# A change to a kernel

A Trainium2 kernel in Tile for eight cores. Each change is traced through the code before it is run; then its result is given, and at the end why.

## The inputs

From the reference program:

~~~python
D_MODEL = 1024
BATCH = 1
SEQ = 512
DEPTH = 2
GRID_W = 64
CTX_LEN = 256
N_EVEN = (DEPTH + 1) // 2
N_ODD = DEPTH // 2
EPS = 1e-6
CHUNK = 128
D_A = D_MODEL
A_GROUPS = 8
A_GROUP_DIM = D_A // A_GROUPS
D_B = D_MODEL
HYENA_ORDER = 2
SHORT_CONV = 3
FILTER_EMB = 33
FILTER_BANDS = (FILTER_EMB - 1) // 2
FILTER_HIDDEN = 64
DECAY_TARGET = 1e-2
FAST_DECAY_PCT = 0.3
SLOW_DECAY_PCT = 1.5
MIN_DECAY = math.log(DECAY_TARGET) / SLOW_DECAY_PCT
MAX_DECAY = math.log(DECAY_TARGET) / FAST_DECAY_PCT
D_IN_EVEN = 2 * D_A + (HYENA_ORDER + 1) * D_B
HEAD_DIM = 128
N_HEADS = D_MODEL // HEAD_DIM
N_KV_HEADS = 2
GQA_GROUP = N_HEADS // N_KV_HEADS
Q_BLOCK = 128
ROPE_THETA = 10000.0
D_QKV = (N_HEADS + 2 * N_KV_HEADS) * HEAD_DIM
D_FF = ((8 * D_MODEL + 3 * 256 - 1) // (3 * 256)) * 256
kernel_name = 'hybrid_gmlp_hyena_gqa_prefix_dit'
_first_inputs = setup_float32
_narrow_inputs = setup_float32
~~~

The reference program's inputs, by name, type and shape, before any split over the cores:

~~~text
x: bfloat16 [1, 512, 1024]
c: bfloat16 [1, 1024]
ctx: bfloat16 [1, 256, 1024]
c_ctx: bfloat16 [1024]
mod_w: bfloat16 [2, 1024, 6144]
mod_b: bfloat16 [2, 6144]
norm1_g: bfloat16 [2, 1024]
norm2_g: bfloat16 [2, 1024]
ffn_w_gu: bfloat16 [2, 1024, 5632]
ffn_w_down: bfloat16 [2, 2816, 1024]
even_w_in: bfloat16 [1, 1024, 5120]
gmlp_ln_g: bfloat16 [1, 1024]
gmlp_ln_b: bfloat16 [1, 1024]
gmlp_w_s: bfloat16 [1, 8, 128, 128]
gmlp_b_s: bfloat16 [1, 8, 128]
hyena_conv_w: bfloat16 [1, 3, 3072]
hyena_conv_b: bfloat16 [1, 3072]
hyena_f_w1: bfloat16 [1, 33, 64]
hyena_f_b1: bfloat16 [1, 64]
hyena_f_w2: bfloat16 [1, 64, 64]
hyena_f_b2: bfloat16 [1, 64]
hyena_f_w3: bfloat16 [1, 64, 4096]
hyena_freq: bfloat16 [1, 2, 64]
hyena_skip: bfloat16 [1, 2, 1024]
even_w_out: bfloat16 [1, 2048, 1024]
attn_w_qkv: bfloat16 [1, 1024, 1536]
attn_q_g: bfloat16 [1, 128]
attn_k_g: bfloat16 [1, 128]
attn_w_o: bfloat16 [1, 1024, 1024]
final_g: bfloat16 [1024]
~~~

## The kernel

This version passes the check below. Parts that the changes do not touch are left out, as marked.

~~~python
import contextlib
import math
import numpy as np
import concourse.bass as bass
from concourse import mybir
from concourse.replica_groups import get_cc_xor_peer_info
from concourse.libnrt import PhysicalAddress, get_dma_mask_from_physical, logical_to_physical_core_id
F32 = mybir.dt.float32
BF16 = mybir.dt.bfloat16
F16 = mybir.dt.float16
I32 = mybir.dt.int32
ACTF = mybir.ActivationFunctionType
OP = mybir.AluOpType
AX = mybir.AxisListType
ALL = ("core_a", "core_b", "hbm")
GROUPS = [list(range(8))]
NL, NCX = 512, 256
NT = NL + NCX
FF = 2816
FH = FF // 2
NM = FH // 128
# ... lines 22 to 29 stand in the diff
        "gmlp_b_s": (None, ALL, None),
        "hyena_skip": (None, None, ALL),
        "ffn_w_down": (None, "hbm", None),
    }
def _tables():
    t = np.arange(512, dtype=np.float64)
# ... lines 36 to 49 left out
    dft = np.concatenate([kt(cos), kt(sin), kt(sf), kt(cf), si, sic], axis=1).astype(np.float16)
# ... lines 51 to 62 left out
    zf = np.concatenate([z1, z2, z3], axis=1)
# ... lines 64 to 67 left out
    dec = np.exp(-tl[:, None] * deltas[None, :])
    dec = dec.reshape(6, 128, 8, 128).transpose(2, 1, 0, 3).reshape(8, 128, 768).astype(np.float16)
# ... lines 70 to 79 left out
    ident = np.eye(128)
# ... lines 81 to 83 left out
def kernel(tc, ins, outs):
    nc = tc.nc
    dft_np, zf_np, dec_np, rope_np, misc_np = _tables()
    dft_d = nc.inline_tensor(dft_np, name="dftc")
    zf_d = nc.inline_tensor(zf_np, name="zfeat")
# ... lines 89 to 91 left out
    V, S, G, T, SP = nc.vector, nc.scalar, nc.gpsimd, nc.tensor, nc.sync
    with contextlib.ExitStack() as st:
        wp = st.enter_context(tc.sbuf_pool(name="wts", bufs=1))
        hys = st.enter_context(contextlib.ExitStack())
        hx = hys.enter_context(tc.sbuf_pool(name="hx", bufs=1))
        hy = hys.enter_context(tc.sbuf_pool(name="hy", bufs=1))
        tp = hys.enter_context(tc.sbuf_pool(name="tmp", bufs=1))
        ps = st.enter_context(tc.psum_pool(name="ps", bufs=1))
        def ptile(shape, dt, tag, bufs=None, name=None):
            return ps.tile(shape, dt, tag=tag, bufs=bufs, name=name or tag)
        def mmp(shape, dt=F32, name="mmp"):
            return ptile(shape, dt, "mm", 5, name)
        def tpp(shape, dt=BF16, name="tpp"):
            return ptile(shape, dt, "tp", 2, name)
        def smp(shape, dt=F32, name="smp"):
            return ptile(shape, dt, "sm", 1, name)
        def after(dma, event):
            info = mybir.DependencyInfo(mybir.DependencyClass.Sync, mybir.DependencyReason.DATA)
            tc.add_manual_dep(dma.ins, event.ins.name, info, reason="load window")
        def ld(event, out, in_):
            d = SP.dma_start(out=out, in_=in_)
            if event is not None:
                after(d, event)
        pid = SP.partition_id()
        misc = wp.tile([128, 384], F16, name="misc")
        Rc = wp.tile([16, 128], BF16, name="Rc")
        Rv1 = wp.tile([28, 128], BF16, name="Rv1")
        Rv2 = wp.tile([42, 128], BF16, name="Rv2")
# ... lines 120 to 150 stand in the diff
                in_=ins["hyena_f_w3"].rearrange("o h (a c) -> (o h) a c", a=4)[:, :, bass.ds(pid * 128, 128)],
            )
        SP.dma_start(
# ... lines 154 to 168 stand in the diff
        ldrow("sk", 2, ins["hyena_skip"][0])
        ldrow("lng", 1, ins["gmlp_ln_g"][:, :])
        ldrow("lnb", 1, ins["gmlp_ln_b"][:, :])
        ldrow("n2", 16, ins["norm2_g"].rearrange("l (k p) -> (l k) p", p=128))
        ldrow("fg", 8, ins["final_g"].rearrange("(k p) -> k p", p=128))
# ... lines 174 to 183 stand in the diff
        Sf = dft[:, 4096:5120].rearrange("p (k f) -> p k f", k=4)
        Cf = dft[:, 5120:6144].rearrange("p (k f) -> p k f", k=4)
        Si = dft[:, 6144:6656]
        Sic = dft[:, 6656:6912]
        wsn = hy.tile([128, 128], BF16, name="wsn")
        bsb = hy.tile([128, 128], BF16, name="bsb")
        guv = ins["ffn_w_gu"].rearrange("l (k p) (g f) -> l p k g f", p=128, g=2)
        hb_id = pid % 2
        def load_gu(l, g, t, event, h0=0, h1=4):
            for h in range(h0, h1):
                ld(event, t[:, 2 * h : 2 * h + 2], guv[l, :, 2 * h : 2 * h + 2, g, bass.ds(hb_id * FH, FH)])
# ... lines 195 to 201 stand in the diff
        V.tensor_copy(identb[:], ident)
        onesb = wp.tile([128, 128], BF16, name="onesb")
        V.memset(onesb[:], 1.0)
        onesf = wp.tile([128, 128], F32, name="onesf")
        V.memset(onesf[:], 1.0)
        epsc = wp.tile([128, 1], F32, name="epsc")
        V.memset(epsc[:], 1e-6)
        exb = wp.tile([128, 1], F32, name="exb")
        V.memset(exb[:], -20 * math.log(2.0))
# ... lines 211 to 275 stand in the diff
            T.matmul(sp_[:], lhsT=onesf[:], rhs=ab[:], start=True, stop=True)
            sinv = wp.tile([128, 2], F32, name=f"sinv{l}{which}")
            V.tensor_scalar(sinv[:], sp_[:], 1.0 / 1024.0, 1e-30, OP.mult, OP.max)
            ss = wp.tile([128, 2], F32, name=f"ss{l}{which}")
            V.reciprocal(ss[:], sinv[:])
            gv = gg[:].rearrange("p a k c -> p (a k) c")
# ... lines 282 to 453 stand in the diff
            for ti, tab in enumerate((Ct, St)):
                p = mmp([128, 4, 128], name="zp")
                for j in range(nj):
                    for t in range(nj):
                        w = ctab(tab, g, t, 128 * j, 128)
                        if ti == 1 and j == 0:
# ... lines 460 to 471 left out
            y = tp.tile([128, 2, 4, 128], BF16, tag="yy", bufs=2, name="yy")
            V.tensor_tensor(y[:, 0, 0:nj], pc[:, 0, 0:nj], pq[:, 0, 0:nj], OP.subtract)
            V.tensor_tensor(y[:, 1, 0:nj], pc[:, 1, 0:nj], pq[:, 1, 0:nj], OP.add)
            return y
        def itab(ti, g, j, lo, n):
            if ti == 1 and j == 0:
# ... lines 478 to 484 stand in the diff
        r1T = totok(r116, 2)
        z1T = hy.tile([128, 6, 128], BF16, name="z1T")
        g1T = hy.tile([128, 6, 128], BF16, name="g1T")
        for g in range(2):
            nj = NJ[g]
            y = spectrum(vbT, g, 0)
            p = mmp([128, 4, 128], name="yp")
            for t in range(nj):
                for i in range(2 * nj):
                    ti, j = divmod(i, nj)
                    T.matmul(p[:, t], lhsT=itab(ti, g, j, 128 * t, 128), rhs=y[:, ti, j], start=(i == 0), stop=(i == 2 * nj - 1))
            sl = slice(TOFF[g], TOFF[g] + nj)
# ... lines 497 to 528 left out
        for g, (a, b) in enumerate(SEG):
            n = b - a
            nj = NJ[g]
# ... lines 532 to 544 left out
        with tc.collective(replica_groups=GROUPS, shared_outs=[yall[:]], sems=2) as cc:
            inc = cc.remote_dma_broadcast_einops(yall[:, 0], ybuf[:, 0], remote_sem=cc.sems[0], rearrange="R p S f -> S p R f")
# ... lines 547 to 550 left out
            for g, (a, b) in enumerate(SEG):
                nj = NJ[g]
                n = b - a
                y = spectrum(z1T, g, 1)
                p = mmp([128, 512], name="y2p")
                for i in range(2 * nj):
# ... lines 557 to 563 stand in the diff
                    ybuf[:, 1, :, o0:o1],
                    tz[:, 0:n].rearrange("p (s t) -> p s t", s=8),
                    r2[:, a:b].rearrange("p (s t) -> p s t", s=8),
                    OP.add,
                )
# ... lines 569 to 579 stand in the diff
        tp = st.enter_context(tc.sbuf_pool(name="tmp2", bufs=2, reuse_waits="tile"))
# ... lines 581 to 587 stand in the diff
        wo = at.tile([128, 8, 1024], BF16, name="wo")
        SEGS = ((0, 64, 0), (64, 96, 1))
        class Norm:
            def __init__(self, l, which, segs):
                self.segs, self.w = segs, segs[-1][1]
# ... lines 593 to 611 left out
            def finish(self, dst, nextf):
                rs, w = self.rstd(), self.w
                warm(nextf, rs[0:1, 0:1])
                for eng, k0, k1 in ((V, 0, 4), (G, 4, 8)):
                    n = k1 - k0
                    eng.tensor_tensor(
                        self.xg[:, k0:k1, 0:w], self.xg[:, k0:k1, 0:w], rs[:, 0:w].unsqueeze(1).to_broadcast([128, n, w]), OP.mult
                    )
                    for a, b, c in self.segs:
                        eng.tensor_tensor(
                            dst[:, k0:k1, a:b], self.xg[:, k0:k1, a:b], self.sh[:, k0:k1, c : c + 1].to_broadcast([128, n, b - a]), OP.add
# ... lines 623 to 629 stand in the diff
            p = mmp([128, 96], name="op")
            for i in range(16):
                a, r = divmod(i, 8)
                T.matmul(p[:], lhsT=wout[:, a * 8 + r, 128 * m : 128 * m + 128], rhs=yall[:, a, r], start=(i == 0), stop=(i == 15))
            ev = gated_add(p, m, 0, 16, SEGS)
# ... lines 635 to 639 left out
        def root_of(arm):
            dst = logical_to_physical_core_id(arm.logical - arm.logical % 8, arm.node_id_4)
            return PhysicalAddress.from_phys(dst, node_id=arm.node_id_4), get_dma_mask_from_physical(int(arm) % 128, dst)
        def pair_send(cc, arm, dst, src, sem):
            peer = get_cc_xor_peer_info(arm.logical, 1, node_id_4=arm.node_id_4)
            cc.remote_dma(
                dst, src, remote_sem=sem, pid=peer.peer_pid, routing_id=peer.peer_routing_id, dma_engine_mask=peer.peer_dma_mask
            )
            return bin(peer.peer_dma_mask).count("1")
        def ffn(l, segs, norm, after_add, hook):
# ... lines 650 to 653 left out
            with tc.collective(replica_groups=GROUPS, shared_outs=[h2[:, 1]], sems=1, alternate_barrier_sems=True) as cc:
                for arm in tc.SwitchCoreId([mybir.EngineType.Pool], n=128):
                    n = pair_send(cc, arm, h2[:, 1], h2[:, 0], cc.sems[0])
                cc.wait_inc(cc.sems[0], n, acquire=[h2[:, 1]])
# ... lines 658 to 677 left out
            pb = at.tile([128, 8, w], BF16, tag="pb", name=f"pb{l}")
            rb = at.tile([128, 8, w], BF16, tag="rb", name=f"rb{l}")
            with tc.collective(replica_groups=GROUPS, shared_outs=[rb[:]], sems=2, alternate_barrier_sems=True) as cc:
                for m in range(8):
                    p = mmp([128, 2, w], name="dnp")
# ... lines 683 to 689 stand in the diff
                        n = pair_send(cc, arm, rb[:, 4 * h : 4 * h + 4], pb[:, 4 * h : 4 * h + 4], cc.sems[h])
                for h in range(2):
                    cc.wait_inc(cc.sems[h], n, acquire=[rb[:, 4 * h : 4 * h + 4]])
            for h in range(2):
                e = V.tensor_tensor(xT[:, 4 * h : 4 * h + 4, 0:w], xT[:, 4 * h : 4 * h + 4, 0:w], rb[:, 4 * h : 4 * h + 4], OP.add)
                after_add(4 * h, 4 * h + 4)
            return e
# ... lines 697 to 708 stand in the diff
                wov_ = ins["attn_w_o"].rearrange("o (k p) n -> p (o k) n", p=128)
                ld(ev, wo[:, 0:4], wov_[:, 0:4])
                ld(ev, wo[:, 4:8], wov_[:, 4:8])
            if mt == NM - 1:
                gate.append(wp.tile([128, 8, FH], BF16, tag="gu0", name="gate1"))
# ... lines 714 to 719 left out
        ev = ffn(0, SEGS, norm, feed1, hook0)
# ... lines 721 to 789 left out
        with tc.collective(replica_groups=GROUPS, shared_outs=[kall[:], vall[:]], sems=2) as cc:
            i1 = cc.remote_dma_broadcast_einops(vall[:], vsb[:], remote_sem=cc.sems[1], repeat="R p f -> S p R f")
            qk_norm_rope(kp, 2, 96, 1, kf, "k")
            i0 = cc.remote_dma_broadcast_einops(kall[:], kf[:].rearrange("p a t -> p (a t)"), remote_sem=cc.sems[0], repeat="R p f -> S p R f")
            qk_norm_rope(qp, 8, 64, 0, qf, "q")
            cc.wait_inc(cc.sems[0], i0, acquire=[kall[:]])
            cc.wait_inc(cc.sems[1], i1, acquire=[vall[:]])
# ... lines 797 to 821 left out
                dn.append(at.tile([128, NM, 1024], BF16, tag="dn", name="dn1"))
# ... lines 823 to 846 left out
        oall = wp.tile([64, 8, 2, 512], BF16, tag="wbig", name="oall")
# ... lines 848 to 879 left out
        for eng, k0, k1 in ((V, 0, 4), (G, 4, 8)):
# ... lines 881 to 887 left out
        with tc.collective(replica_groups=GROUPS, shared_outs=[oall[:]], sems=2, alternate_barrier_sems=True) as cc:
            for arm in tc.SwitchCoreId([mybir.EngineType.Pool], n=512):
                r = arm.logical % 8
                if r:
                    phys, mask = root_of(arm)
                    for h in range(2):
                        cc.remote_dma(
                            oall[:, r, h], osb[:, h], remote_sem=cc.sems[h], pid=phys.pnc, routing_id=phys.rid, dma_engine_mask=mask
                        )
                else:
                    cc.wait_entry_barrier(synchronizes=[])
# ... lines 899 to 902 left out
                    for h in range(2):
                        cc.wait_inc(cc.sems[h], n, acquire=[oall[:, :, h]])
# ... lines 905 to 908 left out
~~~

## The check

Each version is built for the chip and then run in the instruction-level simulator with its race detector on. The run must end, and the outputs must be finite and agree with the reference within bounds. A version can fail by a data race, a semaphore race, a deadlock, NaN or inf, wrong values, a read of memory that it has not written, or a refusal by the build. The simulator fills memory that was never written with NaN and refuses most reads of bytes that still belong to an earlier tile. Tile gives a tile its slot at its first write; tiles of one tag take their slots in the order in which the code first writes them, while other ready work may be reordered; a deadlock over slots is found when the kernel is built. The race detector takes semaphore waits and drains, with what follows from them, as order. Queue order serves between TensorE's matmuls and transposes, except in the row-tile case below; on another engine it does not order a compute instruction's write after an earlier compute instruction's read, whatever the distance. It also counts as data races, when nothing orders them, two engines on one PSUM bank and 32-partition quadrant, reads included; two matmuls from different row tiles of one tiling mode into one bank and quadrant; and two Pool instructions in which different Q7 cores both read or both write the same 16 partitions, the cores being counted from each operand's start partition. A wait on an engine's compute instruction covers its earlier compute instructions. Most reads of SBUF or PSUM bytes last written under another tensor's name are refused, padding included.

## Change 1, to the kernel above

~~~diff
--- before.py
+++ after.py
@@ -22,8 +22,6 @@
 MAGIC = 12582912.0
 def input_shard_spec():
     return {
-        "mod_w": (None, None, ALL),
-        "mod_b": (None, ALL),
         "gmlp_ln_g": (None, ALL),
         "gmlp_ln_b": (None, ALL),
         "gmlp_w_s": (None, ALL, None, None),
@@ -120,31 +118,37 @@
         Rf = hx.tile([4, 128], BF16, name="Rf")
         SP.dma_start(out=Rc[0:8, :], in_=ins["c"].rearrange("o (k p) -> (o k) p", p=128))
         S.dma_start(out=misc[:], in_=misc_d[:, :])
-        SP.dma_start(out=Rc[8:16, :], in_=ins["c_ctx"].rearrange("(k p) -> k p", p=128))
-        S.dma_start(out=Rv1[0:12, :], in_=ins["mod_b"].rearrange("l (q p) -> (l q) p", p=128))
+        S.dma_start(out=Rc[8:16, :], in_=ins["c_ctx"].rearrange("(k p) -> k p", p=128))
+        xo = hx.tile([96, 1024], BF16, name="xo")
+        SP.dma_start(out=xo[0:64, :], in_=ins["x"][0][bass.ds(pid * 64, 64), :])
+        SP.dma_start(out=xo[64:96, :], in_=ins["ctx"][0][bass.ds(pid * 32, 32), :])
+        mbv = ins["mod_b"]
         S.dma_start(out=Rv1[12:28, :], in_=ins["norm1_g"].rearrange("l (k p) -> (l k) p", p=128))
-        modw = [hy.tile([128, 8, 768], BF16, tag="M12", name="modw0")]
         mwv = ins["mod_w"].rearrange("l (k p) n -> l p k n", p=128)
-        xs = hy.tile([128, 6, 1024], BF16, tag="A12", name="xs")
-        xv = ins["x"].rearrange("o (t p) d -> p (o t) d", p=128)
-        cv = ins["ctx"].rearrange("o (t p) d -> p (o t) d", p=128)
+        modwa = hy.tile([128, 8, 256], BF16, tag="M12", name="modwa")
+        gate, up, dn = [], [], []
+        modwb = wp.tile([128, 8, 512], BF16, tag="gu0", name="modwb")
+        modw = [[modwa[:], modwb[:]]]
+        zf = hx.tile([33, 3, NT], BF16, name="zf")
         w1t = hx.tile([33, 64], BF16, name="w1t")
-        zf = hx.tile([33, 3, NT], BF16, name="zf")
-        S.dma_start(out=zf[:].rearrange("p a b -> p (a b)"), in_=zf_d[:, :])
+        w2b = hx.tile([128, 64], BF16, name="w2b")
         w3p = hx.tile([128, 2, 4, 128], BF16, name="w3p")
         G.memset(w3p[:], 0.0)
-        w2b = hx.tile([128, 64], BF16, name="w2b")
         dec = hx.tile([128, 6, 128], F16, name="dec")
-        SP.dma_start(out=xs[:, 0:2], in_=xv[:, 0:2])
+        win = wp.tile([128, 8, 5, 128], BF16, tag="W12", name="win")
+        wiv = ins["even_w_in"].rearrange("o (k p) (s c) -> p (o k) s c", p=128, s=5)
+        slots = [2, 3, 4, 0, 1]
+        SP.dma_start(out=modwa[:], in_=mwv[0, :, :, bass.ds(pid * 256, 256)])
+        S.dma_start(out=zf[:].rearrange("p a b -> p (a b)"), in_=zf_d[:, :])
         SP.dma_start(out=w1t[:], in_=ins["hyena_f_w1"][0])
         SP.dma_start(out=Rf[0:1, 0:64], in_=ins["hyena_f_b1"][:, :])
         SP.dma_start(out=Rf[1:2, 0:64], in_=ins["hyena_f_b2"][:, :])
         SP.dma_start(out=Rf[2:4, 0:64], in_=ins["hyena_freq"][0])
-        SP.dma_start(out=xs[:, 2:4], in_=xv[:, 2:4])
-        for i in range(2):
-            SP.dma_start(out=w2b[64 * i : 64 * i + 64, :], in_=ins["hyena_f_w2"][0])
-        SP.dma_start(out=xs[:, 4:6], in_=cv)
-        SP.dma_start(out=modw[0][:, :, 0:384], in_=mwv[0, :, :, 0:384])
+        for l in range(2):
+            SP.dma_start(out=Rv1[2 * l : 2 * l + 2, :], in_=mbv[l, bass.ds(pid * 256, 256)].rearrange("(q p) -> q p", p=128))
+            SP.dma_start(out=Rv1[4 + 4 * l : 8 + 4 * l, :], in_=mbv[l, bass.ds(pid * 512 + 2048, 512)].rearrange("(q p) -> q p", p=128))
+        for h in range(2):
+            SP.dma_start(out=w2b[64 * h : 64 * h + 64, :], in_=ins["hyena_f_w2"][0])
         for i in range(2):
             SP.dma_start(
                 out=w3p[64 * i : 64 * i + 64, i],
@@ -154,15 +158,16 @@
             out=dec[:].rearrange("p a b -> p (a b)"),
             in_=dec_d.rearrange("r p f -> (r p) f")[bass.ds(pid * 128, 128), :],
         )
-        SP.dma_start(out=modw[0][:, :, 384:768], in_=mwv[0, :, :, 384:768])
-        G.tensor_copy(Rf[:, 64:128], Rf[:, 0:64])
+        def load_win(ev, *which):
+            for i in which:
+                ld(ev, win[:, :, i], wiv[:, :, slots[i], bass.ds(pid * 128, 128)])
+        RV = {"modba": (1, 0), "modbb": (1, 4), "n1": (1, 12)}
         row = [0]
-        RV = {"modb": (1, 0), "n1": (1, 12)}
-        def ldrow(key, n, src, eng=SP):
+        def ldrow(key, n, src):
             a = row[0]
             row[0] += n
             RV[key] = (2, a)
-            eng.dma_start(out=Rv2[a : a + n, :], in_=src)
+            ld(None, Rv2[a : a + n, :], src)
         cwv = ins["hyena_conv_w"].rearrange("o k (t c) -> (o k t) c", t=3)
         ldrow("cw", 9, cwv[:, bass.ds(pid * 128, 128)])
         ldrow("cb", 3, ins["hyena_conv_b"].rearrange("o (t c) -> (o t) c", t=3)[:, bass.ds(pid * 128, 128)])
@@ -174,10 +179,8 @@
         ldrow("qg", 1, ins["attn_q_g"][:, :])
         ldrow("kg", 1, ins["attn_k_g"][:, :])
         assert row[0] == 42, row
-        win = wp.tile([128, 8, 5, 128], BF16, tag="W12", name="win")
-        wiv = ins["even_w_in"].rearrange("o (k p) (s c) -> p (o k) s c", p=128, s=5)
-        slots = [2, 3, 4, 0, 1]
-        xo = hx.tile([96, 1024], BF16, name="xo")
+        load_win(None, 0)
+        G.tensor_copy(Rf[:, 64:128], Rf[:, 0:64])
         dft = hy.tile([128, 4 * 512 * 2 + 4 * 256 * 2 + 512 + 256], F16, tag="A12", name="dft")
         Ct = dft[:, 0:2048].rearrange("p (k f) -> p k f", k=4)
         St = dft[:, 2048:4096].rearrange("p (k f) -> p k f", k=4)
@@ -195,7 +198,6 @@
         def load_dn(l, t, event, k0=0, k1=NM):
             v = ins["ffn_w_down"][l].rearrange("(k p) n -> p k n", p=128)
             ld(event, t[:, k0:k1], v[:, k0:k1])
-        gate, up, dn = [wp.tile([128, 8, FH], BF16, tag="gu0", name="gate0")], [], []
         ident = misc[:, 0:128]
         swap = misc[:, 128:256]
         identb = wp.tile([128, 128], BF16, name="identb")
@@ -211,65 +213,49 @@
         dummy = wp.tile([1, 8], F32, name="dummy")
         def warm(func, dep):
             S.activation(dummy[:, 0:1], dep, func, scale=0.0)
-        def nrsqrt(dst, src, scale, eps, shape):
+        def nrsqrt(dst, src, scale, eps, shape, its=2):
             a = tp.tile(shape, F32, tag="nra", name="nra")
             t = tp.tile(shape, F32, tag="nrt", name="nrt")
             V.tensor_scalar(a[:], src, scale, eps, OP.mult, OP.add)
             V.tensor_scalar(dst.bitcast(I32), a[:].bitcast(I32), 1, None, OP.logical_shift_right)
             V.tensor_scalar(dst.bitcast(I32), dst.bitcast(I32), -1, 0x5F3759DF, OP.mult, OP.add)
-            for _ in range(3):
+            for _ in range(its):
                 V.tensor_tensor(t[:], dst, dst, OP.mult)
                 V.scalar_tensor_tensor(t[:], t[:], -0.5, a[:], OP.mult, OP.mult)
                 V.scalar_tensor_tensor(dst, t[:], 1.5, dst, OP.add, OP.mult)
-        cT = tpp([128, 16], name="cT")
-        T.transpose(cT[:], Rc[:], identb[0:16, 0:16])
-        csil = wp.tile([128, 16], F32, name="csil")
-        S.activation(csil[:], cT[:], ACTF.Silu)
-        cm = wp.tile([128, 8, 4], BF16, name="cm")
-        chi = cm[:, :, 0:2].rearrange("p k c -> p c k")
-        clo = cm[:, :, 2:4].rearrange("p k c -> p c k")
-        csv = csil[:].rearrange("p (c k) -> p c k", c=2)
-        V.tensor_copy(chi, csv)
-        V.tensor_tensor(clo, csv, chi, OP.subtract)
-        fvp = tpp([128, 4], name="fvp")
-        T.transpose(fvp[:], Rf[:], identb[0:4, 0:4])
-        fv = hx.tile([128, 4], F32, name="fv")
-        V.tensor_copy(fv[:], fvp[:])
-        V.tensor_scalar(fv[:, 2:4], fv[:, 2:4], 1.0 / (2 * math.pi), None, OP.mult)
-        vp = tpp([128, 28], name="vp")
-        T.transpose(vp[:], Rv1[:], identb[0:28, 0:28])
-        vecs1 = wp.tile([128, 28], F32, name="vecs1")
-        V.tensor_copy(vecs1[:], vp[:])
         vecs2 = wp.tile([128, 42], F32, name="vecs2")
         def vec(key, i=0, n=1):
             w, a = RV[key]
             return (vecs1 if w == 1 else vecs2)[:, a + i : a + i + n]
-        modT = []
+        modT = {}
         NRM = {}
-        def mod_mm(l):
-            mp = smp([128, 6, 4], name=f"mp{l}")
-            for q in range(6):
+        def mod_mm(l, part):
+            n, key = ((2, "modba"), (4, "modbb"))[part]
+            w = modw[l][part]
+            mp = smp([128, n, 4], name=f"mp{l}{part}")
+            for q in range(n):
                 for k in range(8):
-                    T.matmul(mp[:, q], lhsT=modw[l][:, k, 128 * q : 128 * q + 128], rhs=cm[:, k], start=(k == 0), stop=(k == 7))
-            ml = wp.tile([128, 6, 2], F32, name=f"ml{l}")
-            b = vec("modb", 6 * l, 6).unsqueeze(2).to_broadcast([128, 6, 2])
-            mh = wp.tile([128, 6, 2], F32, name=f"mh{l}")
+                    T.matmul(mp[:, q], lhsT=w[:, k, 128 * q : 128 * q + 128], rhs=cm[:, k], start=(k == 0), stop=(k == 7))
+            ml = wp.tile([128, n, 2], F32, name=f"ml{l}{part}")
+            b = vec(key, n * l, n).unsqueeze(2).to_broadcast([128, n, 2])
+            mh = wp.tile([128, n, 2], F32, name=f"mh{l}{part}")
             V.tensor_tensor(mh[:], mp[:, :, 0:2], b, OP.add)
             V.tensor_tensor(ml[:], mp[:, :, 2:4], mh[:], OP.add)
-            mT = wp.tile([128, 8, 12], F32, name=f"modT{l}")
-            with tc.collective(replica_groups=GROUPS, shared_outs=[mT[:]], sems=1) as cc:
-                inc = cc.remote_dma_broadcast_einops(
-                    mT[:], ml[:].rearrange("p a b -> p (a b)"), remote_sem=cc.sems[0], repeat="R p f -> S p R f"
-                )
-                cc.wait_inc(cc.sems[0], inc, acquire=[mT[:]])
-            modT.append(mT[:].rearrange("p r (a c) -> p (r a) c", c=2))
+            mT = wp.tile([128, 8, 2 * n], F32, name=f"modT{l}{part}")
+            modT[l, part] = mT[:].rearrange("p r (a c) -> p (r a) c", c=2)
+            return mT, ml
+        def mod_send(cc, sem, mT, ml):
+            return cc.remote_dma_broadcast_einops(
+                mT[:], ml[:].rearrange("p a b -> p (a b)"), remote_sem=sem, repeat="R p f -> S p R f"
+            )
+        def md(l, j, n=1):
+            return modT[l, 0][:, j : j + n] if j < 16 else modT[l, 1][:, j - 16 : j - 16 + n]
         def mod_gain(l, which):
             key, jsh, jsc = (("n1", 0, 8), ("n2", 24, 32))[which]
-            m = modT[l]
             gg = wp.tile([128, 2, 8, 2], F32, name=f"gs{l}{which}")
             nb = vec(key, 8 * l, 8).unsqueeze(2).to_broadcast([128, 8, 2])
-            got = V.scalar_tensor_tensor(gg[:, 0], m[:, jsc : jsc + 8], 1.0, nb, OP.add, OP.mult)
-            V.tensor_copy(gg[:, 1], m[:, jsh : jsh + 8])
+            got = V.scalar_tensor_tensor(gg[:, 0], md(l, jsc, 8), 1.0, nb, OP.add, OP.mult)
+            V.tensor_copy(gg[:, 1], md(l, jsh, 8))
             ab = wp.tile([128, 2], F32, name=f"ab{l}{which}")
             V.tensor_reduce(ab[:], gg[:].rearrange("p a k c -> p c a k"), AX.XY, OP.add, apply_absolute_value=True)
             sp_ = smp([128, 2], name="sp")
@@ -282,172 +268,219 @@
             V.tensor_tensor(gv, gv, ss[:].unsqueeze(1).to_broadcast([128, 16, 2]), OP.mult)
             NRM[l, which] = (gg[:, 0], gg[:, 1], sinv, ss)
             return got
-        mod_mm(0)
-        ev = mod_gain(0, 0)
-        for i in (4, 0, 1, 2, 3):
-            ld(ev, win[:, :, i], wiv[:, :, slots[i], bass.ds(pid * 128, 128)])
-            if i == 4:
-                ld(ev, dft[:, 0:2048], dft_d[:, 0:2048])
-                ld(ev, dft[:, 2048:4096], dft_d[:, 2048:4096])
-                ld(ev, dft[:, 4096:], dft_d[:, 4096:])
-        ld(ev, wsn[:], ins["gmlp_w_s"][0, 0])
-        ld(ev, bsb[:], ins["gmlp_b_s"][0].to_broadcast([128, 128]))
-        ld(ev, xo[0:64, :], ins["x"][0][bass.ds(pid * 64, 64), :])
-        ld(ev, xo[64:96, :], ins["ctx"][0][bass.ds(pid * 32, 32), :])
-        GS0, SH0, INV0, _ = NRM[0, 0]
+        SEG = ((0, NL), (NL, NT))
+        hX = hy.tile([128, 8 * NT], F16, tag="X12", name="hX")
+        hTl = hX[:, 0:4096].rearrange("p (r k t) -> p r k t", r=8, k=8)
+        hTc = hX[:, 4096:6144].rearrange("p (r k t) -> p r k t", r=8, k=8)
+        hT = hy.tile([128, 8, NT], F16, name="hT")
+        own = hy.tile([128, 8, 64], F16, name="own")
+        ownc = hy.tile([128, 8, 32], F16, name="ownc")
         wout = wp.tile([128, 16, 1024], BF16, tag="wbig", name="wout")
         wov = ins["even_w_out"].rearrange("o (k p) n -> p (o k) n", p=128)
-        for i in range(4):
-            ld(ev, wout[:, 4 * i : 4 * i + 4], wov[:, 4 * i : 4 * i + 4])
-        ssx = wp.tile([128, 6], F32, name="ssx")
-        junk = hx.tile([128, 1024], BF16, name="junk")
-        junk2 = hx.tile([128, 1024], BF16, name="junk2")
-        for t in range(6):
-            if t % 2 == 0:
-                S.activation(junk[:], xs[:, t], ACTF.Square, accum_out=ssx[:, t : t + 1])
-            else:
-                V.scalar_tensor_tensor(junk2[:], xs[:, t], 1.0, xs[:, t], OP.mult, OP.mult, accum_out=ssx[:, t : t + 1])
-        rsx = wp.tile([128, 6], F32, name="rsx")
-        nrsqrt(rsx[:], ssx[:], 1.0 / 1024, 1e-6, [128, 6])
-        xn = hy.tile([128, 6, 1024], F16, tag="X12", name="xn")
-        for t in range(6):
-            V.tensor_scalar(xn[:, t], xs[:, t], rsx[:, t : t + 1], None, OP.mult)
-        w1p = hx.tile([33, 2, 128], BF16, name="w1p")
-        G.memset(w1p[:], 0.0)
-        G.tensor_copy(w1p[:, 0, 0:64], w1t[:])
-        G.tensor_copy(w1p[:, 1, 64:128], w1t[:])
-        w2f = hx.tile([128, 128], F32, name="w2f")
-        G.memset(w2f[:], 0.0)
-        G.tensor_copy(w2f[0:64, 0:64], w2b[0:64, :])
-        G.tensor_copy(w2f[64:128, 64:128], w2b[64:128, :])
-        def sin_layer(dst, mms, i):
-            p = mmp([128, 384], name="sinp")
-            for n, (lhsT, rhs) in enumerate(mms):
-                T.matmul(p[:], lhsT=lhsT, rhs=rhs, start=(n == 0), stop=(n == len(mms) - 1))
-            arg = hx.tile([128, 384], F32, tag="sarg", name="sarg")
-            V.tensor_scalar(arg[:], p[:], fv[:, i : i + 1], fv[:, 2 + i : 3 + i], OP.add, OP.mult)
-            kk = hx.tile([128, 384], F32, tag="skk", name="skk")
-            V.tensor_scalar(kk[:], arg[:], MAGIC, None, OP.add)
-            V.scalar_tensor_tensor(kk[:], kk[:], MAGIC, arg[:], OP.subtract, OP.subtract)
-            S.activation(dst[:], kk[:], ACTF.Sin, scale=-6.283185)
-        hid1 = hx.tile([128, 384], F32, name="hid1")
-        sin_layer(hid1, [(w1p[:, h], zf[:, i, 384 * h : 384 * h + 384]) for h in range(2) for i in range(3)], 0)
-        hid2 = hx.tile([128, 384], F16, name="hid2")
-        sin_layer(hid2, [(w2f[:], hid1[:])], 1)
-        hd = hx.tile([128, 6, 4, 128], BF16, tag="hd", name="hd")
-        lp = [None, None]
-        invn = hy.tile([128, 2, 256], F32, name="invn")
-        for t in range(6):
-            p = mmp([128, 4, 128], name="hp")
-            T.matmul(p[:], lhsT=hid2[:, 128 * (t % 3) : 128 * (t % 3) + 128], rhs=w3p[:, t // 3], start=True, stop=True)
-            V.tensor_tensor(hd[:, t], p[:], dec[:, t].unsqueeze(1).to_broadcast([128, 4, 128]), OP.mult)
-            if t in (0, 4):
-                V.memset(hd[0:1, t, 2:4], 0.0)
-            habs = hx.tile([128, 4, 128], BF16, tag="habs", bufs=2, name="habs")
-            S.activation(habs[:], hd[:, t], ACTF.Abs)
-            g = 0 if t < 4 else 1
-            if t in (0, 4):
-                lp[g] = mmp([128, 512], name="l1p")
-            T.matmul(lp[g][:], lhsT=onesb[:], rhs=habs[:], start=(t in (0, 4)), stop=(t in (3, 5)))
-            if t in (3, 5):
-                l1 = tp.tile([128, 256], F32, tag="l1", name="l1")
-                S.copy(l1[:], lp[g][:, 0:256])
-                V.tensor_tensor(l1[:], l1[:], lp[g][:, 256:512], OP.add)
-                V.reciprocal(invn[:, g], l1[:])
-        hT = hy.tile([128, 8, NT], F16, name="hT")
-        SEG = ((0, NL), (NL, NT))
-        for k in range(8):
-            xp = tpp([128, NT], F16, name="xp")
-            for t in range(6):
-                T.transpose(xp[:, 128 * t : 128 * t + 128], xn[:, t, 128 * k : 128 * k + 128], ident)
-            for c, (a, b) in enumerate(SEG):
-                if k % 2:
-                    V.tensor_scalar(hT[:, k, a:b], xp[:, a:b], GS0[:, k, c : c + 1], SH0[:, k, c : c + 1], OP.mult, OP.add)
-                else:
-                    S.activation(hT[:, k, a:b], xp[:, a:b], ACTF.Identity, scale=GS0[:, k, c : c + 1], bias=SH0[:, k, c : c + 1])
         hsd = hx.tile([128, 2, 6, 256], BF16, tag="hsd", name="hsd")
         hs, hdf = hsd[:, 0], hsd[:, 1]
-        hf_ = hd[:, :, 0:2].rearrange("p t a c -> p t (a c)")
-        hb_ = hd[:, :, 2:4].rearrange("p t a c -> p t (a c)")
-        V.tensor_tensor(hs, hf_, hb_, OP.add)
-        V.tensor_tensor(hdf, hf_, hb_, OP.subtract)
+        with tc.manual_schedule(engines={mybir.EngineType.PE, mybir.EngineType.Activation, mybir.EngineType.DVE}):
+            cT = tpp([128, 16], name="cT")
+            T.transpose(cT[:], Rc[:], identb[0:16, 0:16])
+            csil = wp.tile([128, 16], F32, name="csil")
+            S.activation(csil[:], cT[:], ACTF.Silu)
+            cm = wp.tile([128, 8, 4], BF16, name="cm")
+            chi = cm[:, :, 0:2].rearrange("p k c -> p c k")
+            clo = cm[:, :, 2:4].rearrange("p k c -> p c k")
+            csv = csil[:].rearrange("p (c k) -> p c k", c=2)
+            V.tensor_copy(chi, csv)
+            V.tensor_tensor(clo, csv, chi, OP.subtract)
+            xj = hx.tile([96, 1024], BF16, tag="hd", name="xj")
+            ssx = hx.tile([96, 1], F32, name="ssx")
+            S.activation(xj[:], xo[:], ACTF.Square, accum_out=ssx[:])
+            rsx = hx.tile([96, 1], F32, name="rsx")
+            nrsqrt(rsx[:], ssx[:], 1.0 / 1024, 1e-6, [96, 1])
+            xn = hx.tile([96, 1024], F16, name="xn")
+            V.tensor_scalar(xn[:], xo[:], rsx[:], None, OP.mult)
+            vp = tpp([128, 28], name="vp")
+            T.transpose(vp[:], Rv1[:], identb[0:28, 0:28])
+            xnp = tpp([128, 8, 96], F16, name="xnp")
+            for k in range(8):
+                T.transpose(xnp[:, k], xn[:, 128 * k : 128 * k + 128], ident[0:96, 0:96])
+            S.copy(own[:], xnp[:, :, 0:64])
+            xsent = S.copy(ownc[:], xnp[:, :, 64:96])
+            vecs1 = wp.tile([128, 28], F32, name="vecs1")
+            V.tensor_copy(vecs1[:], vp[:])
+            mTa, mla = mod_mm(0, 0)
+            with tc.collective(replica_groups=GROUPS, shared_outs=[hTl, hTc, mTa[:]], sems=3) as cc:
+                im = mod_send(cc, cc.sems[2], mTa, mla)
+                il = cc.remote_dma_broadcast_einops(
+                    hX[:, 0:4096].rearrange("p (r f) -> p r f", r=8), own[:].rearrange("p k t -> p (k t)"), remote_sem=cc.sems[0], repeat="R p f -> S p R f"
+                )
+                ic = cc.remote_dma_broadcast_einops(
+                    hX[:, 4096:6144].rearrange("p (r f) -> p r f", r=8), ownc[:].rearrange("p k t -> p (k t)"), remote_sem=cc.sems[1], repeat="R p f -> S p R f"
+                )
+                cc.wait_inc(cc.sems[2], im, acquire=[mTa[:]])
+                cc.wait_inc(cc.sems[0], il, acquire=[hTl])
+                cc.wait_inc(cc.sems[1], ic, acquire=[hTc])
+            fvp = tpp([128, 4], name="fvp")
+            T.transpose(fvp[:], Rf[:], identb[0:4, 0:4])
+            fv = hx.tile([128, 4], F32, name="fv")
+            V.tensor_copy(fv[:], fvp[:])
+            V.tensor_scalar(fv[:, 2:4], fv[:, 2:4], 1.0 / (2 * math.pi), None, OP.mult)
+            w1p = hx.tile([33, 2, 128], BF16, name="w1p")
+            G.memset(w1p[:], 0.0)
+            G.tensor_copy(w1p[:, 0, 0:64], w1t[:])
+            G.tensor_copy(w1p[:, 1, 64:128], w1t[:])
+            w2f = hx.tile([128, 128], F32, name="w2f")
+            G.memset(w2f[:], 0.0)
+            G.tensor_copy(w2f[0:64, 0:64], w2b[0:64, :])
+            G.tensor_copy(w2f[64:128, 64:128], w2b[64:128, :])
+            def sin_layer(dst, mms, i):
+                p = mmp([128, 384], name="sinp")
+                for n, (lhsT, rhs) in enumerate(mms):
+                    T.matmul(p[:], lhsT=lhsT, rhs=rhs, start=(n == 0), stop=(n == len(mms) - 1))
+                arg = hx.tile([128, 384], F32, tag="sarg", name="sarg")
+                V.tensor_scalar(arg[:], p[:], fv[:, i : i + 1], fv[:, 2 + i : 3 + i], OP.add, OP.mult)
+                kk = hx.tile([128, 384], F32, tag="skk", name="skk")
+                V.tensor_scalar(kk[:], arg[:], MAGIC, None, OP.add)
+                V.scalar_tensor_tensor(kk[:], kk[:], MAGIC, arg[:], OP.subtract, OP.subtract)
+                S.activation(dst[:], kk[:], ACTF.Sin, scale=-6.283185)
+            hid1 = hx.tile([128, 384], F32, name="hid1")
+            sin_layer(hid1, [(w1p[:, h], zf[:, i, 384 * h : 384 * h + 384]) for h in range(2) for i in range(3)], 0)
+            ev = mod_gain(0, 0)
+            GS0, SH0, INV0, _ = NRM[0, 0]
+            load_win(ev, 4, 1)
+            ld(ev, dft[:, 0:2048], dft_d[:, 0:2048])
+            ld(ev, dft[:, 2048:4096], dft_d[:, 2048:4096])
+            ld(ev, dft[:, 4096:], dft_d[:, 4096:])
+            ld(ev, modwb[:], mwv[0, :, :, bass.ds(pid * 512 + 2048, 512)])
+            load_win(ev, 2, 3)
+            ld(ev, wsn[:], ins["gmlp_w_s"][0, 0])
+            ld(ev, bsb[:], ins["gmlp_b_s"][0].to_broadcast([128, 128]))
+            for k in range(8):
+                V.tensor_scalar(
+                    hT[:, k, 0:NL].rearrange("p (r t) -> p r t", r=8), hTl[:, :, k], GS0[:, k, 0:1], SH0[:, k, 0:1], OP.mult, OP.add
+                )
+                S.activation(
+                    hT[:, k, NL:NT].rearrange("p (r t) -> p r t", r=8), hTc[:, :, k], ACTF.Identity, scale=GS0[:, k, 1:2], bias=SH0[:, k, 1:2]
+                )
+            hid2 = hx.tile([128, 384], F16, name="hid2")
+            sin_layer(hid2, [(w2f[:], hid1[:])], 1)
+            vp2 = tpp([128, 42], name="vp2")
+            T.transpose(vp2[:], Rv2[:], identb[0:42, 0:42])
+            V.tensor_copy(vecs2[:], vp2[:])
+            cwe = wp.tile([128, 9, 2], F32, name="cwe")
+            V.tensor_tensor(cwe[:], vec("cw", 0, 9).unsqueeze(2).to_broadcast([128, 9, 2]), INV0[:].unsqueeze(1).to_broadcast([128, 9, 2]), OP.mult)
+            hb = []
+            hbt = hy.tile([128, 3, NT], F32, tag="M12", name="hbt")
+            m4 = hy.tile([128, 4, NT], F32, tag="X12", name="m4")
+            r1, r2, sg, uT = m4[:, 0], m4[:, 1], m4[:, 2], m4[:, 3]
+            v16 = hx.tile([128, 3, NT], BF16, tag="hd", name="v16")
+            vb16, x116, r116 = v16[:, 0], v16[:, 1], v16[:, 2]
+            tT = hx.tile([128, 3, 6, 128], BF16, name="tT")
+            def totok(src, i, scales=None):
+                d = tT[:, i]
+                p = tpp([128, 6, 128], name="ttp")
+                for t in range(6):
+                    T.transpose(p[:, t], src[:, 128 * t : 128 * t + 128], identb[:])
+                if scales is None:
+                    S.copy(d[:], p[:])
+                else:
+                    S.mul(d[:, 0:4], p[:, 0:4], scales[0])
+                    S.mul(d[:, 4:6], p[:, 4:6], scales[1])
+                return d
+            def inproj(s):
+                ht = hbt[:, s]
+                for g, (a, b) in enumerate(SEG):
+                    n = b - a
+                    p = mmp([128, 512], name="ip")
+                    for k in range(8):
+                        T.matmul(p[:, 0:n], lhsT=win[:, k, s], rhs=hT[:, k, a:b], start=(k == 0), stop=(k == 7))
+                    S.activation(ht[:, a:b], p[:, 0:n], ACTF.Identity, bias=vec("cb", s), scale=cwe[:, 3 + s, g : g + 1])
+                    V.scalar_tensor_tensor(ht[:, a + 1 : b], p[:, 0 : n - 1], cwe[:, s, g : g + 1], ht[:, a + 1 : b], OP.mult, OP.add)
+                    V.scalar_tensor_tensor(ht[:, a : b - 1], p[:, 1:n], cwe[:, 6 + s, g : g + 1], ht[:, a : b - 1], OP.mult, OP.add)
+                return ht
+            vb = inproj(0)
+            hd = hx.tile([128, 6, 4, 128], BF16, tag="hd", name="hd")
+            habs = hx.tile([128, 6, 4, 128], BF16, name="habs")
+            for t in range(6):
+                p = mmp([128, 4, 128], name="hp")
+                T.matmul(p[:], lhsT=hid2[:, 128 * (t % 3) : 128 * (t % 3) + 128], rhs=w3p[:, t // 3], start=True, stop=True)
+                V.tensor_tensor(hd[:, t], p[:], dec[:, t].unsqueeze(1).to_broadcast([128, 4, 128]), OP.mult)
+                if t in (0, 4):
+                    V.memset(hd[0:1, t, 2:4], 0.0)
+                S.activation(habs[:, t], hd[:, t], ACTF.Abs)
+                if t in (3, 5):
+                    sl = slice(0, 4) if t == 3 else slice(4, 6)
+                    V.tensor_tensor(hs[:, sl], hd[:, sl, 0:2].rearrange("p t a c -> p t (a c)"), hd[:, sl, 2:4].rearrange("p t a c -> p t (a c)"), OP.add)
+                    G.tensor_tensor(hdf[:, sl], hd[:, sl, 0:2].rearrange("p t a c -> p t (a c)"), hd[:, sl, 2:4].rearrange("p t a c -> p t (a c)"), OP.subtract)
+            junk2 = hx.tile([128, 128], BF16, name="junk2")
+            gv = hy.tile([128, 6, 128], F32, name="gv")
+            st_ = wp.tile([128, 2, 6], F32, name="st_")
+            for t in range(6):
+                g = 0 if t < 4 else 1
+                p = mmp([128, 512], name="vp2")
+                for k in range(8):
+                    T.matmul(p[:, 0:128], lhsT=hT[:, k, 128 * t : 128 * t + 128], rhs=win[:, k, 4], start=(k == 0), stop=(k == 7))
+                S.activation(gv[:, t], p[:, 0:128], ACTF.Gelu, scale=INV0[:, g : g + 1], accum_out=st_[:, 0, t : t + 1])
+                V.scalar_tensor_tensor(junk2[:], gv[:, t], 1.0, gv[:, t], OP.mult, OP.mult, accum_out=st_[:, 1, t : t + 1])
+            xop = tpp([128, 8, 96], name="xop")
+            for k in range(8):
+                T.transpose(xop[:, k], xo[:, 128 * k : 128 * k + 128], identb[0:96, 0:96])
+            xT = wp.tile([128, 8, 96], F32, name="xT")
+            S.copy(xT[:], xop[:])
+            G.tensor_copy(vb16[:], vb)
+            vbT = totok(vb16, 0)
+            l1p = smp([128, 2, 2], name="l1p")
+            for g, ts in enumerate((range(4), range(4, 6))):
+                for o in range(2):
+                    for t in ts:
+                        for fb in range(2):
+                            T.matmul(
+                                l1p[:, g, o : o + 1],
+                                lhsT=habs[:, t, 2 * fb + o],
+                                rhs=onesb[:, 0:1],
+                                start=(t == ts[0] and fb == 0),
+                                stop=(t == ts[-1] and fb == 1),
+                            )
+            invT = wp.tile([128, 2, 2], F32, name="invT")
+            V.reciprocal(invT[:], l1p[:])
+            invn = wp.tile([128, 2], F32, name="invn")
+            for g in range(2):
+                V.tensor_scalar(invn[:, g : g + 1], invT[:, g, 1:2], 1.0 / (512, 256)[g], None, OP.mult)
         def ctab(tab, g, k, lo, n):
             if g == 0:
                 return tab[:, k, lo : lo + n]
             return tab[:, k, 2 * lo : 2 * (lo + n) : 2]
         NJ = (4, 2)
         TOFF = (0, 4)
+        sta = wp.tile([128, 8, 12], F32, name="sta")
+        mTb, mlb = mod_mm(0, 1)
+        gate.append(wp.tile([128, 8, FH], BF16, tag="gu0", name="gate0"))
+        with tc.collective(replica_groups=GROUPS, shared_outs=[sta[:], mTb[:]], sems=2) as cc:
+            im = mod_send(cc, cc.sems[1], mTb, mlb)
+            inc = cc.remote_dma_broadcast_einops(sta[:], st_[:].rearrange("p a b -> p (a b)"), remote_sem=cc.sems[0], repeat="R p f -> S p R f")
+            cc.wait_inc(cc.sems[0], inc, acquire=[sta[:]])
+            cc.wait_inc(cc.sems[1], im, acquire=[mTb[:]])
+        sts = wp.tile([128, 2, 6], F32, name="sts")
+        ev = V.tensor_reduce(sts[:].rearrange("p a b -> p (a b)"), sta[:].rearrange("p r f -> p f r"), AX.X, OP.add)
+        for i in range(4):
+            ld(ev, wout[:, 4 * i : 4 * i + 4], wov[:, 4 * i : 4 * i + 4])
+        load_gu(0, 0, gate[0], ev)
         H = []
         for g in range(2):
             nj = NJ[g]
-            h = hy.tile([128, 2, 3, nj, 128], F16, name=f"H{g}")
+            h = hy.tile([128, 2, 3, nj, 128], BF16, name=f"H{g}")
             H.append(h)
             for ti, (tab, src) in enumerate(((Ct, hs), (St, hdf))):
                 for j in range(nj):
                     p = mmp([128, 2, 128], name="fp")
                     for t in range(nj):
                         T.matmul(p[:].rearrange("p a c -> p (a c)"), lhsT=ctab(tab, g, t, 128 * j, 128), rhs=src[:, TOFF[g] + t], start=(t == 0), stop=(t == nj - 1))
-                    V.tensor_tensor(h[:, :, ti, j], p[:], invn[:, g].rearrange("p (a c) -> p a c", a=2), OP.mult)
+                    (V.tensor_copy if (j + ti) % 2 else S.copy)(h[:, :, ti, j], p[:])
             p = mmp([128, 2, 128], name="fp")
             for t in range(nj):
                 T.matmul(p[:].rearrange("p a c -> p (a c)"), lhsT=ctab(Cf, g, t, 0, 128), rhs=hs[:, TOFF[g] + t], start=(t == 0), stop=(t == nj - 1))
-            V.tensor_tensor(h[:, :, 2, 0], p[:], invn[:, g].rearrange("p (a c) -> p a c", a=2), OP.mult)
+            V.tensor_copy(h[:, :, 2, 0], p[:])
             G.tensor_copy(h[:, :, 2, 1:], h[:, :, 0, 1:])
             V.tensor_scalar(h[0:1, :, 0, 0], h[0:1, :, 0, 0], 0.5, None, OP.mult)
             V.tensor_scalar(h[0:1, :, 2, 0], h[0:1, :, 2, 0], 0.5, None, OP.mult)
-        vp2 = tpp([128, 42], name="vp2")
-        T.transpose(vp2[:], Rv2[:], identb[0:42, 0:42])
-        V.tensor_copy(vecs2[:], vp2[:])
-        gv = hy.tile([128, 6, 128], F32, name="gv")
-        st_ = wp.tile([128, 2, 6], F32, name="st_")
-        for t in range(6):
-            g = 0 if t < 4 else 1
-            p = mmp([128, 512], name="vp2")
-            for k in range(8):
-                T.matmul(p[:, 0:128], lhsT=hT[:, k, 128 * t : 128 * t + 128], rhs=win[:, k, 4], start=(k == 0), stop=(k == 7))
-            S.activation(gv[:, t], p[:, 0:128], ACTF.Gelu, scale=INV0[:, g : g + 1], accum_out=st_[:, 0, t : t + 1])
-            V.scalar_tensor_tensor(junk2[:, 0:128], gv[:, t], 1.0, gv[:, t], OP.mult, OP.mult, accum_out=st_[:, 1, t : t + 1])
-        sta = wp.tile([128, 8, 12], F32, name="sta")
-        with tc.collective(replica_groups=GROUPS, shared_outs=[sta[:]], sems=1) as cc:
-            inc = cc.remote_dma_broadcast_einops(sta[:], st_[:].rearrange("p a b -> p (a b)"), remote_sem=cc.sems[0], repeat="R p f -> S p R f")
-            cc.wait_inc(cc.sems[0], inc, acquire=[sta[:]])
-        sts = wp.tile([128, 2, 6], F32, name="sts")
-        ev = V.tensor_reduce(sts[:].rearrange("p a b -> p (a b)"), sta[:].rearrange("p r f -> p f r"), AX.X, OP.add)
-        load_gu(0, 0, gate[0], ev)
-        cwe = wp.tile([128, 9, 2], F32, name="cwe")
-        V.tensor_tensor(cwe[:], vec("cw", 0, 9).unsqueeze(2).to_broadcast([128, 9, 2]), INV0[:].unsqueeze(1).to_broadcast([128, 9, 2]), OP.mult)
-        hb = []
-        hbt = hy.tile([128, 3, NT], F32, tag="M12", name="hbt")
-        m4 = hy.tile([128, 4, NT], F32, tag="X12", name="m4")
-        r1, r2, sg, uT = m4[:, 0], m4[:, 1], m4[:, 2], m4[:, 3]
-        v16 = hx.tile([128, 3, NT], BF16, tag="hd", name="v16")
-        vb16, x116, r116 = v16[:, 0], v16[:, 1], v16[:, 2]
-        tT = hx.tile([128, 3, 6, 128], BF16, tag="hsd", name="tT")
-        def totok(src, i, scales=None):
-            d = tT[:, i]
-            p = tpp([128, 6, 128], name="ttp")
-            for t in range(6):
-                T.transpose(p[:, t], src[:, 128 * t : 128 * t + 128], identb[:])
-            if scales is None:
-                S.copy(d[:], p[:])
-            else:
-                S.mul(d[:, 0:4], p[:, 0:4], scales[0])
-                S.mul(d[:, 4:6], p[:, 4:6], scales[1])
-            return d
-        def inproj(s):
-            ht = hbt[:, s]
-            for g, (a, b) in enumerate(SEG):
-                n = b - a
-                p = mmp([128, 512], name="ip")
-                for k in range(8):
-                    T.matmul(p[:, 0:n], lhsT=win[:, k, s], rhs=hT[:, k, a:b], start=(k == 0), stop=(k == 7))
-                S.activation(ht[:, a:b], p[:, 0:n], ACTF.Identity, bias=vec("cb", s), scale=cwe[:, 3 + s, g : g + 1])
-                V.scalar_tensor_tensor(ht[:, a + 1 : b], p[:, 0 : n - 1], cwe[:, s, g : g + 1], ht[:, a + 1 : b], OP.mult, OP.add)
-                V.scalar_tensor_tensor(ht[:, a : b - 1], p[:, 1:n], cwe[:, 6 + s, g : g + 1], ht[:, a : b - 1], OP.mult, OP.add)
-            return ht
-        vb = inproj(0)
-        G.tensor_copy(vb16[:], vb)
-        vbT = totok(vb16, 0)
         def spectrum(zt, g, o):
             nj = NJ[g]
             zb = tp.tile([128, 2, 4, 128], BF16, tag="zb", bufs=2, name="zb")
@@ -478,7 +511,8 @@
                 return Si[:, lo : lo + n] if g == 0 else Sic[:, lo : lo + n]
             return ctab(Ct if ti == 0 else St, g, j, lo, n)
         x1 = inproj(1)
-        G.tensor_copy(x116[:], x1)
+        for g, (a, b) in enumerate(SEG):
+            G.tensor_scalar(x116[:, a:b], x1[:, a:b], invT[:, g, 0:1], None, OP.mult)
         x1T = totok(x116, 1, (1.0 / 512, 1.0 / 256))
         V.scalar_tensor_tensor(r1, vb, vec("sk", 0), x1, OP.mult, OP.mult)
         G.tensor_copy(r116[:], r1)
@@ -557,7 +591,7 @@
                     ti, j = divmod(i, nj)
                     T.matmul(p[:, 0:n], lhsT=y[:, ti, j], rhs=itab(ti, g, j, 0, n), start=(i == 0), stop=(i == 2 * nj - 1))
                 tz = tp.tile([128, 512], F32, tag="tz", name="tz")
-                V.scalar_tensor_tensor(tz[:, 0:n], p[:, 0:n], 1.0 / n, sg[:, a:b], OP.mult, OP.add)
+                V.scalar_tensor_tensor(tz[:, 0:n], p[:, 0:n], invn[:, g : g + 1], sg[:, a:b], OP.mult, OP.add)
                 V.tensor_tensor(tz[:, 0:n], tz[:, 0:n], x2[:, a:b], OP.mult)
                 o0, o1, w = OWN[g]
                 V.tensor_tensor(
@@ -569,11 +603,6 @@
             cc.remote_dma_broadcast_einops(yall[:, 1], ybuf[:, 1], remote_sem=cc.sems[1], rearrange="R p S f -> S p R f")
             cc.wait_inc(cc.sems[0], inc, acquire=[yall[:, 0]])
             cc.wait_inc(cc.sems[1], inc, acquire=[yall[:, 1]])
-        xop = tpp([128, 8, 96], name="xop")
-        for k in range(8):
-            T.transpose(xop[:, k], xo[:, 128 * k : 128 * k + 128], identb[0:96, 0:96])
-        xT = wp.tile([128, 8, 96], F32, name="xT")
-        S.copy(xT[:], xop[:])
         mod_gain(0, 1)
         hys.close()
         at = st.enter_context(tc.sbuf_pool(name="att", bufs=1, reuse_waits="tile"))
@@ -581,7 +610,8 @@
         up.append(at.tile([128, 8, FH], BF16, tag="gu1", name="up0"))
         dn.append(at.tile([128, NM, 1024], BF16, tag="dn", name="dn0"))
         load_gu(0, 1, up[0], None)
-        modw.append(wp.tile([128, 8, 768], BF16, tag="W12", name="modw1"))
+        modw1 = wp.tile([128, 8, 768], BF16, tag="W12", name="modw1")
+        modw.append([modw1[:, :, 0:256], modw1[:, :, 256:768]])
         wqkv = wp.tile([128, 8, 1536], BF16, tag="wbig", name="wqkv")
         wqv = ins["attn_w_qkv"].rearrange("o (k p) n -> p (o k) n", p=128)
         rope = at.tile([128, 2, 96], F32, name="rope")
@@ -623,7 +653,7 @@
                         )
         def gated_add(p, m, l, j, segs):
             for a, b, c in segs:
-                e = V.scalar_tensor_tensor(xT[:, m, a:b], p[:, a:b], modT[l][:, j + m, c : c + 1], xT[:, m, a:b], OP.mult, OP.add)
+                e = V.scalar_tensor_tensor(xT[:, m, a:b], p[:, a:b], md(l, j + m)[:, 0, c : c + 1], xT[:, m, a:b], OP.mult, OP.add)
             return e
         norm = Norm(0, 1, SEGS)
         for m in range(8):
@@ -683,7 +713,7 @@
                     for mt in range(NM):
                         T.matmul(p[:], lhsT=dn[l][:, mt, 128 * m : 128 * m + 128], rhs=act[:, mt], start=(mt == 0), stop=(mt == NM - 1))
                     for a, b, c in segs:
-                        S.activation(pb[:, m, a:b], p[:, 1, a:b], ACTF.Copy, scale=modT[l][:, 40 + m, c : c + 1])
+                        S.activation(pb[:, m, a:b], p[:, 1, a:b], ACTF.Copy, scale=md(l, 40 + m)[:, 0, c : c + 1])
                     gated_add(p[:, 0], m, l, 40, segs)
                 for arm in tc.SwitchCoreId([mybir.EngineType.Pool], n=128):
                     for h in range(2):
@@ -697,12 +727,18 @@
         norm1 = None
         def hook0(mt, e):
             if mt == 0:
-                ld(e, modw[1][:], mwv[1])
+                ld(e, modw1[:, :, 0:256], mwv[1, :, :, bass.ds(pid * 256, 256)])
+                ld(e, modw1[:, :, 256:768], mwv[1, :, :, bass.ds(pid * 512 + 2048, 512)])
                 ld(e, rope[:].rearrange("p a b -> p (a b)"), rope_d.rearrange("r p f -> (r p) f")[bass.ds(pid * 128, 128), :])
                 ld(e, wqkv[:, 0:4], wqv[:, 0:4])
                 ld(e, wqkv[:, 4:8], wqv[:, 4:8])
             if mt == 5:
-                mod_mm(1)
+                m0, m1 = mod_mm(1, 0), mod_mm(1, 1)
+                with tc.collective(replica_groups=GROUPS, shared_outs=[m0[0][:], m1[0][:]], sems=2) as cc:
+                    i0 = mod_send(cc, cc.sems[0], *m0)
+                    i1 = mod_send(cc, cc.sems[1], *m1)
+                    cc.wait_inc(cc.sems[0], i0, acquire=[m0[0][:]])
+                    cc.wait_inc(cc.sems[1], i1, acquire=[m1[0][:]])
             if mt == 9:
                 ev = mod_gain(1, 0)
                 mod_gain(1, 1)
~~~

### Trace

**Step 1, hunk by hunk.**
- Spec: `mod_w`, `mod_b` lose their sharding.
- Loads: `xs` goes; `xo` [96,1024] loads early; modulation weights become `modwa` (tag M12) and `modwb` (tag gu0); `Rv1` rows 0 to 11 are loaded by core offset.
- `load_win` and a smaller `ldrow`; `gate0` is created later.
- `nrsqrt` takes two iterations; `mod_mm` takes a part; `modT` becomes a dict read through `md`.
- Each core normalizes its own 96 tokens and broadcasts them into `hX` (tag X12) in a collective with three semaphores, under `manual_schedule` for PE, Activation and DVE.
- `tT` leaves tag hsd; `habs` becomes one tile; tag hd now holds `xj`, `hd`, `v16`.
- The filter norm moves from `H` to `invT` and `invn`; `H` becomes BF16.
- `sta` and the second modulation part share a collective.
- `x116` and `tz` get the new scales; `xT` moves earlier.
- `modw1`'s load and the layer-1 modulation broadcast are split in two.

**Step 2, modulation indices.** Is column order kept? Part 0 loads `bass.ds(pid * 256, 256)`: core 0 holds chunks 0 and 1, core 3 holds 6 and 7, core 7 holds 14 and 15. `"p r (a c) -> p (r a) c"` with a=2 gives chunk 2r+a. Part 1 starts at 2048 + 512·pid, so core 0 holds chunks 16 to 19 and core 7 holds 44 to 47; `md` subtracts 16. The calls ask for 0, 8, 16, 24, 32 and 40, each inside one part. `md(l, j + m)[:, 0, c : c + 1]` is [128,1].

Biases: rows `2 * l : 2 * l + 2` and `4 + 4 * l : 8 + 4 * l` match `vec(key, n * l, n)` from bases 0 and 4. Rows 12 to 27 are n1, so all 28 rows are written before `vp` is transposed. With the spec entries gone, the tensors are whole and the offsets reach 6144 at pid 7. `Rv2` counts 9+3+2+1+1+16+8+1+1 = 42.

**Step 3, the token gather.** `own` is [128,8,64], 512 elements a partition; `hX[:, 0:4096]` is eight such runs, in core order. `hTl[:, :, k]` is [128,8,64] and lands in `hT[:, k, 0:NL]` viewed as (r t), token 64r+t, which agrees with `bass.ds(pid * 64, 64)`. For context, 2048 = 8·8·32 and the token is 512+32r+t. `xnp` is 8·96·2 = 1536 bytes, inside one 2 KiB bank, F16 from F16 as a transpose requires.

Could a wait be met by another transfer? The three broadcasts use `cc.sems[2]`, `[0]` and `[1]`, and each wait uses its own count and acquires its own view. `hX` is X12's first tenant; `m4` is first written by the later `r1`, after both reads into `hT`.

**Step 4, tags.** Does `v16`, created before `hd`, take the slot first? Slots follow first writes: `xj` by the Square, `hd` by the `hd[:, t]` products, `v16` by `G.tensor_copy(vb16[:], vb)` after them. `hd` is read last by the Abs and the sum and difference, all written before that copy. PE reaches `totok(vb16, 0)` after the hp matmuls, so nothing waits backwards.

M12: `modwa` is last read in `mod_mm(0, 0)`, before `inproj(0)` writes `hbt`. gu0: `modwb` is loaded after `mod_gain(0, 0)`, read in `mod_mm(0, 1)`, and `gate0` is loaded after `ev` of the later reduce. W12 passes from `win` to `modw1` as before.

**Step 5, fixed order on three engines.** Can program order lock? Tag tp has two slots: cT, vp, xnp, fvp, vp2, xop, ttp. xnp needs cT, freed by Silu; fvp needs vp, freed by the `vecs1` copy, which precedes `mod_mm(0, 0)` on DVE. The copy reads only `vp`, which PE writes, and the DVE operations ahead of it need nothing written after it. Tag sm has one: mp00, sp, l1p, mp01, each read by DVE before the next. mm has five slots and every tile is read straight after its matmuls. The Pool waits of the gather need `mla` and `own`, produced earlier in all three orders. `ld(ev, ...)` hangs loads on a DVE operation which needs none of those loads; `load_win(None, 0)` is independent. No cycle is seen.

**Step 6, the filter norm.** Is the scale on the right axis? In `l1p`, `lhsT=habs[:, t, 2 * fb + o]` is time by channel, and a column of ones gives a channel per partition. fb 0 and 1 add the forward and backward halves, as the removed code did. Four accumulation groups share the bank, but run one after another; the Trainium skill's PSUM page says `first_mm` clears bits, not data, so a finished column survives the next start.

Order 0 is token-major, so its factor goes through `x116`, scaled per channel and segment before `totok` applies 1/512 or 1/256; `r1` uses unscaled `x1`, so the skip term stays clean. Order 1 is channel-major, and `invn` is `invT[:, g, 1:2]` times 1/512 or 1/256, replacing `1.0 / n`. Both orders are scaled once in the printed lines; the combining lines are partly left out.

`H` holds unnormalized sums in BF16; range is safe, with some rounding added. Two Newton steps leave an error near 5e-6, below BF16 rounding.

**Step 7, operands.** Do the new Pool operations touch PSUM? `hdf` reads `hd`, `x116` reads `x1` in `hbt` with an SBUF scalar; all are SBUF and start at partition 0. PSUM evacuations stay on DVE and ACT. `S.activation(xj[:], xo[:] ...)` writes all 96 rows of `ssx`. `pid` offsets appear only on SP queues.

**Step 8, space and reads.** Per partition: habs +4096, tT +4608, xn +2048, own and ownc +1536; M12 −3072, junk and junk2 −3840, invn −2048, l1 −1024. Growth is about 2.3 KB. The whole cannot be formed from what is printed; the visible tiles come to roughly 200,000 bytes of about 213,000, so refusal is possible but not shown.

`xT` is filled from `xo` while `hx` is open, and lives in `wp`. `mod_gain(0, 1)` reads part 1 after `acquire=[mTb[:]]`. `win` gets indices 0, 4, 1, 2, 3: all five.

**Step 9, layer 1.** `mod_mm(1, 0)` and `mod_mm(1, 1)` take the sm bank in turn; `modw1` columns 0:256 and 256:768 match the two loads; each result has its own semaphore. `mod_gain(1, 0)` runs at mt 9, after both waits at mt 5.

**Step 10, weighing.** No fault was found. The riskiest new access is the remote write into `hX`, closed by `cc.wait_inc(cc.sems[0], il, acquire=[hTl])` and its twin for `hTc`. Residual risk lies in space, BF16 rounding of `H` and the rules of `manual_schedule`. The forecast is a pass.

Verdict before the run: it passes the check (chance of passing: 77 in 100).

### Result

The version passed the check.

## Why change 1 passed

A near version read memory that it had not written, or went out of bounds:

~~~text
concourse.bass_interp.WorkerFailure: Worker process crashed during simulation: 1 (exit code 1), 2 (exit code 1), 3 (exit code 1), 4 (exit code 1), 5 (exit code 1), 6 (exit code 1), 7 (exit code 1), 8 (exit code 1)
Worker 1 raised RuntimeError: Attempt to read data for sbuf tensor win_131 (id: 19) accessed memory that's uninitialized
(The other workers' errors are in this exception's `raised`, and on stderr.)
~~~

From that version to this one:

~~~diff
--- before.py
+++ after.py
@@ -346,4 +346,12 @@
             ev = mod_gain(0, 0)
             GS0, SH0, INV0, _ = NRM[0, 0]
+            load_win(ev, 4, 1)
+            ld(ev, dft[:, 0:2048], dft_d[:, 0:2048])
+            ld(ev, dft[:, 2048:4096], dft_d[:, 2048:4096])
+            ld(ev, dft[:, 4096:], dft_d[:, 4096:])
+            ld(ev, modwb[:], mwv[0, :, :, bass.ds(pid * 512 + 2048, 512)])
+            load_win(ev, 2, 3)
+            ld(ev, wsn[:], ins["gmlp_w_s"][0, 0])
+            ld(ev, bsb[:], ins["gmlp_b_s"][0].to_broadcast([128, 128]))
             for k in range(8):
                 V.tensor_scalar(
@@ -437,12 +445,4 @@
             for g in range(2):
                 V.tensor_scalar(invn[:, g : g + 1], invT[:, g, 1:2], 1.0 / (512, 256)[g], None, OP.mult)
-        load_win(ev, 4, 1)
-        ld(ev, dft[:, 0:2048], dft_d[:, 0:2048])
-        ld(ev, dft[:, 2048:4096], dft_d[:, 2048:4096])
-        ld(ev, dft[:, 4096:], dft_d[:, 4096:])
-        ld(ev, modwb[:], mwv[0, :, :, bass.ds(pid * 512 + 2048, 512)])
-        load_win(ev, 2, 3)
-        ld(ev, wsn[:], ins["gmlp_w_s"][0, 0])
-        ld(ev, bsb[:], ins["gmlp_b_s"][0].to_broadcast([128, 128]))
         def ctab(tab, g, k, lo, n):
             if g == 0:
~~~

The rule comes from the code and the message: Tile takes dependencies from the order in which the code writes the instructions, so a load written after a read cannot supply that read.

The tightest place is `win`. `inproj(0)` reads `win[:, k, 0]`, filled by `load_win(None, 0)`. Next, inside the `manual_schedule` block, the six-trip `gv` loop uses `rhs=win[:, k, 4]`. In the passing version `load_win(ev, 4, 1)` stands right after `mod_gain(0, 0)`, before that loop, so its matmuls wait for the load.

The near version differs only in moving the eight load lines below the block. There `load_win(ev, 4, 1)` follows the loop that needs index 4, and the run reports `win_131` uninitialized. The message gives no index. The code leaves index 4, the only one besides 0 read in the block. `dft`, `modwb` and index 1 have their first printed reads below both positions; indices 2 and 3 have no printed read, and the left-out lines that could hold one stand below both positions too.

The anchor makes no cycle: `ev` is the `gg[:, 0]` operation, which reads `md(0, 8, 8)` and `n1`, needing none of these loads. The gather is kept by `acquire=[hTl]`, `acquire=[hTc]` and `acquire=[mTb[:]]` or `[mTa[:]]` for each modulation part.

The trace in hindsight. Steps 5 and 8 come nearest: the anchor needs none of its loads, and "`win` gets indices 0, 4, 1, 2, 3: all five". Neither checks that index 4 is loaded before the `gv` loop, where the near version fails, and step 10 ranks `hX` riskiest instead.

Step 5 is loose in "The Pool waits of the gather": by default `wait_inc` executes nothing and holds no engine; later accesses to the acquired buffers wait. Its conclusion of no cycle stands.

Recounted, step 8's changes are +12288 and −9984, or 2304 bytes. "roughly 200,000 bytes of about 213,000" is an estimate of the printed tiles alone; left-out tiles add to it. Step 6's single scaling rests partly on left-out lines. The pass settles space and slot order at the build and rounding in the simulator; the chip is not run.

To carry over. When loads and reads of one tile are moved in a Tile kernel, check for each slice read that its load is written above the first read, not merely that every slice is loaded somewhere.
